# A change to a kernel

A Trainium2 kernel in Tile for eight cores. Each change is traced through the code before it is run; then its result is given, and at the end why.

## The inputs

From the reference program:

~~~python
D_MODEL = 1024
BATCH = 1
SEQ = 512
DEPTH = 1
CHUNK = 64
MIX_WIDTH = D_MODEL
ATTN_WIDTH = MIX_WIDTH // 2
ATTN_HEAD_DIM = 64
ATTN_HEADS = ATTN_WIDTH // ATTN_HEAD_DIM
ATTN_KV_HEADS = max(1, ATTN_HEADS // 4)
ATTN_GROUP = ATTN_HEADS // ATTN_KV_HEADS
WINDOW = 128
WIN_CHUNKS = WINDOW // CHUNK
DN_WIDTH = MIX_WIDTH - ATTN_WIDTH
DN_HEAD_DIM = 128
DN_HEADS = DN_WIDTH // DN_HEAD_DIM
DN_CONV_WIDTH = 4
N_EXPERTS = 32
TOP_K = 4
D_FF = D_MODEL
SWIGLU_LIMIT = 7.0
SWIGLU_ALPHA = 1.702
MOE_BLOCK = 128
NORM_EPS = 1e-6
IN_SIZES = (ATTN_HEADS * ATTN_HEAD_DIM, ATTN_KV_HEADS * ATTN_HEAD_DIM, ATTN_KV_HEADS * ATTN_HEAD_DIM,
            DN_WIDTH, DN_WIDTH, DN_WIDTH, DN_WIDTH, DN_HEADS, DN_HEADS)
IN_WIDTH = sum(IN_SIZES)
IN_SPLITS = tuple(int(s) for s in np.cumsum(IN_SIZES)[:-1])
kernel_name = "hybrid_swa_sink_gdn_moe_block"
~~~

## The kernel

This version passes the check below. Parts that the changes do not touch are left out, as marked.

~~~python
from concourse import mybir, bass
BF = mybir.dt.bfloat16
F = mybir.dt.float32
I32 = mybir.dt.int32
A = mybir.AluOpType
AF = mybir.ActivationFunctionType
X = mybir.AxisListType.X
E8 = ("core_a", "core_b", "hbm")
RG = [list(range(8))]
EPS = 1e-6
C = 128
def input_shard_spec():
    return {
        "expert_w_gate_up": (None, E8, None, None),
        "expert_w_down": (None, E8, None, None),
        "expert_b_gate_up": (None, E8, None),
    }
class Arena:
    def __init__(self, pool, limit):
        self.pool, self.limit, self.held, self.names = pool, limit, [], {}
    def __call__(self, name, shape, dtype, s, e):
        if name in self.names:
            return self.pool.tile(shape, dtype, name=name, tag=name, offset=self.names[name])
        n = 1
        for d in shape[1:]:
            n *= d
        size = -(-n * mybir.dt.size(dtype) // 32) * 32
        self.place(name, size, s, e)
        return self.pool.tile(shape, dtype, name=name, tag=name, offset=self.names[name])
    def place(self, name, size, s, e):
        off = 0
        for o, z, s2, e2 in sorted(self.held):
            if s2 <= e and s <= e2 and o < off + size and off < o + z:
                off = o + z
        assert off + size <= self.limit, (name, off, size, [(q, sum(h[1] for h in self.held if h[2] <= q <= h[3])) for q in range(s, e + 1)])
        self.held.append((off, size, s, e))
        self.names[name] = off
def kernel(tc, ins, outs):
    nc = tc.nc
    V, S, G, T, P = nc.vector, nc.scalar, nc.gpsimd, nc.tensor, nc.sync
# ... lines 41 to 44 left out
    E = mybir.EngineType
    SYNC = mybir.DependencyInfo(mybir.DependencyClass.Sync, mybir.DependencyReason.DATA)
    def merge(gens, until=None):
        while gens:
            for g in list(gens):
                try:
                    next(g)
                except StopIteration:
                    gens.remove(g)
                    if g is until:
                        return
    with tc.sbuf_pool(name="sb", bufs=1) as pool, tc.psum_pool(name="pp", bufs=8) as pp:
        al = Arena(pool, 207 * 1024)
        def ps(dt=F):
            return pp.tile([128, 512] if dt == F else [128, 1024], dt, name="ps", tag="ps")
        spans = {"w00": (0, 60), "w01": (0, 60), "w10": (0, 60), "w11": (0, 52), "w20": (0, 52),
                 "w21": (30, 52), "w02": (30, 60), "w12": (30, 60), "w22": (30, 60)}
        for nm, (s0, e0) in spans.items():
            al.place(nm, 16384, s0, e0)
        for nm, kb, s0 in (
            [("acc", 8, 40), ("S1", 4, 40), ("Sg", 4, 40)]
            + [("y%d_" % e, 2, 40) for e in range(4)]
            + [("sgt%d" % e, 1, 40) for e in range(4)]
            + [("xe0", 2, 40), ("xe1", 2, 40), ("act0", 2, 50), ("act1", 2, 50), ("act2", 2, 50), ("act3", 2, 50), ("ga0", 2, 50), ("ga1", 2, 50), ("eex", 2, 50), ("up", 2, 50)]
        ):
# ... lines 70 to 72 left out
        W = al("W", [128, 8, 648], BF, 0, 10)
# ... lines 74 to 93 left out
        S.dma_start(out=wmix[:], in_=ins["norm_mix_w"][0].rearrange("(p k) -> p k", k=8))
        hd = ap_ // 2
        hf = ap_ % 2
        S.dma_start(out=cw[:, 0:128], in_=cwv[:, bass.ds(hd * 128 + 512, 128)])
        S.dma_start(out=cw[:, 128:256], in_=cwv[:, bass.ds(hd * 128, 128)])
        S.dma_start(out=cw[:, 256:320], in_=cwv[:, bass.ds(hd * 128 + hf * 64 + 1024, 64)])
        S.dma_start(out=cw[:, 320:384], in_=cwv[:, bass.ds(hd * 128 + (1 - hf) * 64 + 1024, 64)])
# ... lines 101 to 106 left out
        P.dma_start(out=W[:, :, 392:520], in_=wv[:, :, bass.ds(hd * 128 + 768, 128)])
        P.dma_start(out=W[:, :, 520:584], in_=wv[:, :, bass.ds(hd * 128 + hf * 64 + 1792, 64)])
        P.dma_start(out=W[:, :, 584:648], in_=wv[:, :, bass.ds(hd * 128 + (1 - hf) * 64 + 1792, 64)])
        P.dma_start(out=W[:, :, 0:64], in_=wv[:, :, bass.ds(sp * 64, 64)])
        P.dma_start(out=W[:, :, 64:128], in_=wv[:, :, bass.ds((sp // 4) * 64 + 512, 64)])
        P.dma_start(out=W[:, :, 256:264], in_=wv[:, :, 2816:2824])
        P.dma_start(out=W[:, :, 128:192], in_=wv[:, :, bass.ds((sp // 4) * 64 + 640, 64)])
        P.dma_start(out=W[:, :, 192:256], in_=wv[:, :, bass.ds(hd * 128 + hf * 64 + 2304, 64)])
        P.dma_start(out=par[:, 0:1], in_=ins["dn_a_log"][0, bass.ds(hd, 1)].partition_broadcast(128))
        P.dma_start(out=par[:, 1:2], in_=ins["dn_dt_bias"][0, bass.ds(hd, 1)].partition_broadcast(128))
        P.dma_start(out=wqk2[:, 0:1], in_=ins["attn_q_norm_w"][0].unsqueeze(1))
        P.dma_start(out=wqk2[:, 1:2], in_=ins["attn_k_norm_w"][0].unsqueeze(1))
        P.dma_start(out=sinks[:], in_=ins["attn_sinks"][0, bass.ds(sp, 1)].partition_broadcast(128))
        P.dma_start(out=onw[:], in_=ins["dn_out_norm_w"][0, bass.ds(hf * 64, 64)].partition_broadcast(128))
        wov = ins["w_out"][0]
        P.dma_start(out=wo[0:64, :, :], in_=wov[0:512, :].rearrange("(r p) n -> p r n", p=64))
        P.dma_start(out=wo[64:128, :, :], in_=wov[512:1024, :].rearrange("(r p) n -> p r n", p=64))
        P.dma_start(out=wr[:], in_=ins["router_w"][0].rearrange("(p k) n -> p k n", k=8))
        P.dma_start(out=wffk[:], in_=ins["norm_ffn_w"][0].rearrange("(p k) -> p k", k=8))
        P.dma_start(out=wffn[:], in_=ins["norm_ffn_w"][0].partition_broadcast(64))
        P.dma_start(out=rb[:], in_=ins["router_b"][0].partition_broadcast(64))
        P.dma_start(out=xo[:], in_=x[0, bass.ds(sp * 64, 64), :])
        P.dma_start(out=bdn[:], in_=ins["expert_b_down"][0])
        P.dma_start(out=bcol[:], in_=ins["expert_b_gate_up"][0].rearrange("e (a p m) -> p (e a) m", a=2, m=8))
        wgu_d, wd_d = ins["expert_w_gate_up"], ins["expert_w_down"]
        wt = {}
        late = ((0, 2), (3, 0), (3, 1), (1, 2), (2, 2), (3, 2))
        def load_w(e, j, after=None):
            wt[e, j] = w = al(("w00", "w01", "w10")[j] if e == 3 else "w%d%d" % (e, j), [128, 8, 1024], BF, 0, 0)
            src = (
                wgu_d[0, e].rearrange("(p k) n -> p k n", k=8)[:, :, j * 1024 : (j + 1) * 1024]
                if j < 2
                else wd_d[0, e].rearrange("(p k) n -> p k n", k=8)
            )
            n = 8 if (e, j) in late else 4
            for q in range(0, 8, n):
                d = P.dma_start(out=w[:, q : q + n, :], in_=src[:, q : q + n, :])
                if after is not None:
                    tc.add_manual_dep(d.ins, after.ins.name, SYNC)
# ... lines 146 to 164 left out
        tk = al("tk", [128, 4, 2], BF, 0, 60)
        iota1 = al("iota1", [128, C], BF, 0, 60)
        V.memset(onesb[:], 1.0)
        V.memset(wz[:], 0.0)
        V.memset(epst[:], EPS)
        V.memset(neg[:], -1e30)
        G.affine_select(out=identb[:], in_=onesb[:], pattern=[[-1, 128]], compare_op=A.is_equal, fill=0.0, base=0, channel_multiplier=1)
        V.memset(onesf[:], 1.0)
        G.affine_select(out=identf[:], in_=onesf[:], pattern=[[-1, 128]], compare_op=A.is_equal, fill=0.0, base=0, channel_multiplier=1)
        G.affine_select(out=sel4[:], in_=onesb[0:4, :].unsqueeze(1).to_broadcast([4, 4, 128]),
                        pattern=[[-1, 4], [0, 128]], compare_op=A.is_equal, fill=0.0, base=0, channel_multiplier=1)
        pads = [al("pad%d" % g, [128, 516], BF, 0, 19) for g in range(3)]
        for g in range(3):
# ... lines 178 to 181 left out
        def late_consts():
            G.affine_select(out=trib[:], in_=onesb[:], pattern=[[1, 128]], compare_op=A.is_gt, fill=0.0, base=0, channel_multiplier=-1)
            for i, n in enumerate((2, 8, 32)):
                b3 = blk[:, i, :].rearrange("p (a b) -> p a b", b=n)
                o3 = onesb[:].rearrange("p (a b) -> p a b", b=n)
                G.affine_select(out=b3, in_=o3, pattern=[[-n, 128 // n], [0, n]], compare_op=A.is_ge, fill=0.0, base=0, channel_multiplier=1)
                G.affine_select(out=b3, in_=b3, pattern=[[n, 128 // n], [0, n]], compare_op=A.is_ge, fill=0.0, base=n - 1, channel_multiplier=-1)
            G.iota(iota_i[:], pattern=[[1, C]], base=1, channel_multiplier=0)
            G.tensor_copy(iota1[:], iota_i[:])
            G.memset(selt[:], 0.0)
            G.iota(tk_i[:, :, 0], pattern=[[0, 4]], base=0, channel_multiplier=4)
# ... lines 193 to 198 left out
        def rsq(o, i, n):
            p = o.shape[0]
            S.activation(o, i, AF.Ln, scale=1.0 / n, bias=epst[0:p, :])
            S.activation(o, o, AF.Exp, scale=-0.5)
        def warm(n):
            pw_ = ps()
            for _ in range(n):
                T.matmul(pw_[:], lhsT=onesb[:], rhs=wz[:], start=True, stop=True)
        def fl(ap):
            return ap.rearrange("p t c -> p (t c)")
        def bc(col4, n):
            return col4.unsqueeze(2).to_broadcast([col4.shape[0], 4, n])
        man = tc.manual_schedule(engines={E.PE, E.Activation, E.DVE, E.Pool})
        man.__enter__()
        vp = nc.vector.partition_id()
# ... lines 214 to 223 left out
        def wscale(eng, c0, c1):
            eng.tensor_tensor(Wp[:, :, c0:c1], W[:, :, c0:c1], wmix[:].unsqueeze(2).to_broadcast([128, 8, c1 - c0]), A.mult)
        pts = []
        for t in range(4):
            pt = ps(BF)
            pts.append(pt)
            for k in range(8):
                T.transpose(pt[:, 128 * k : 128 * (k + 1)], xk[:, t, k, :], identb[:])
        def evac(eng, t):
            eng(xT[:, :, 128 * t : 128 * (t + 1)], pts[t][:].rearrange("p (k f) -> p k f", k=8))
        def ssq(t):
            if t != 1:
                S.activation(junk[:], x_sb[:, t, :], AF.Square, accum_out=ss[:, t : t + 1])
            else:
                V.scalar_tensor_tensor(out=junk2[:], in0=x_sb[:, t, :], scalar=1.0, in1=x_sb[:, t, :], op0=A.mult, op1=A.mult, accum_out=ss[:, t : t + 1])
        ssq(0)
        evac(V.tensor_copy, 0)
        ssq(1)
        evac(S.copy, 1)
        ssq(2)
        evac(V.tensor_copy, 2)
# ... lines 245 to 253 left out
        def rowbc(dst, cols, mask=None):
            for t in range(4):
                d = dst[:, 128 * t : 128 * (t + 1)]
                T.matmul(d, lhsT=cols[:, t : t + 1].to_broadcast([128, 128]), rhs=identf[:], start=True, stop=mask is None)
                if mask is not None:
                    T.matmul(d, lhsT=identb[:], rhs=mask[:], start=False, stop=True)
        diag = al("diag", [128, 3, 4, 128], BF, 0, 19)
        pcs = []
        for j in range(4):
            pc = ps()
            pcs.append(pc)
            T.matmul(pc[:, 0:384], lhsT=sel4[:, j, :], rhs=cw[:], start=True, stop=True)
        for j in range(4):
# ... lines 267 to 270 left out
        def proj(g):
            c0 = 264 + 128 * g
            pg = ps()
            pgs.append(pg)
            for k in range(8):
                T.matmul(pg[:], lhsT=Wp[:, k, c0 : c0 + 128], rhs=xT[:, k, :], start=(k == 0), stop=(k == 7))
        def pad_(g):
            V.tensor_tensor(pads[g][:, 3:515], pgs[g][:], Rb[:], A.mult)
        def conv(g):
            pc = ps()
            for j in range(4):
                T.matmul(pc[:], lhsT=diag[:, g, j, :], rhs=pads[g][:, j : j + 512], start=(j == 0), stop=(j == 3))
            S.activation(fT[g][:], pc[:], AF.Silu)
# ... lines 284 to 291 left out
        def attn_norm(t):
            qk = tok[:, t, 0:128]
            sqa = al("sqa%d" % (t % 2), [128, 128], F, 10, 29)
            s2 = ssa[:, 2 * t : 2 * t + 2]
            V.tensor_tensor(sqa[:], qk, qk, A.mult)
            V.tensor_reduce(s2, sqa[:].rearrange("p (a d) -> p a d", a=2), axis=X, op=A.add)
            rsq(s2, s2, 64)
            V.tensor_tensor(qkn[:, t, :].rearrange("p (a d) -> p a d", a=2), qk.rearrange("p (a d) -> p a d", a=2), s2.unsqueeze(2).to_broadcast([128, 2, 64]), A.mult)
        def attn_tr(t):
            if t % 2 == 0:
                aps.append(ps())
            pq = aps[-1]
            c = 128 * (t % 2)
            T.transpose(pq[0:64, c : c + 128], qkn[:, t, 0:64], identf[:])
            T.transpose(pq[0:64, 256 + c : 384 + c], qkn[:, t, 64:128], identf[:])
            if t % 2:
                hl = slice(128 * (t - 1), 128 * (t + 1))
                V.tensor_scalar(aq[:, hl], pq[0:64, 0:256], wqk[:], None, A.mult)
                S.copy(ak[:, hl], pq[0:64, 256:512])
        def tokp(t):
            pt = ps()
            for k in range(8):
                lh = xT[:, k, 128 * t : 128 * (t + 1)]
                T.matmul(pt[:, 0:264], lhsT=lh, rhs=Wp[:, k, 0:264], start=(k == 0), stop=(k == 7), skip_group_check=True)
                if k < 7:
                    T.matmul(pt[:, 0:128], lhsT=lh, rhs=wlo[:, k, :], start=False, stop=False, skip_group_check=True)
                if k == 6:
                    lh7 = xT[:, 7, 128 * t : 128 * (t + 1)]
                    T.matmul(pt[:, 0:128], lhsT=lh7, rhs=wlo[:, 7, :], start=False, stop=False, skip_group_check=True)
            S.activation(tok[:, t, :], pt[:, 0:264], AF.Copy, scale=rs[:, t : t + 1])
        pr = ps()
        proj(0)
        rowbc(pr, rs)
        S.copy(Rb[:], pr[:])
        proj(1)
        pad_(0)
# ... lines 328 to 363 left out
        for t in range(4):
            tl = slice(128 * t, 128 * (t + 1))
            T.transpose(pk[:, tl], kT[:, tl], identb[:])
            T.transpose(pv[:, tl], vT[:, tl], identb[:])
# ... lines 368 to 386 left out
        def decay():
            for t in range(4):
                tl = slice(128 * t, 128 * (t + 1))
                T.matmul(pkk[:, tl], lhsT=kT[:, tl], rhs=kT[:, tl], start=True, stop=True)
                T.matmul(pqk[:, tl], lhsT=kT[:, tl], rhs=qT[:, tl], start=True, stop=True)
            y = al("y", [128, 2, 4], F, 10, 29)
            y1 = al("y1", [128, 2, 4], F, 10, 29)
            V.tensor_scalar(y[:, 0, :], tok[:, :, bass.ds(vh + 256, 1)].rearrange("p t o -> p (t o)"), -1.0, None, A.mult)
            V.tensor_scalar(y[:, 1, :], tok[:, :, bass.ds(vh + 260, 1)].rearrange("p t o -> p (t o)"), par3[:, 1:2], None, A.add)
            V.scalar_tensor_tensor(out=y1[:], in0=y[:], scalar=-1.0, in1=y[:], op0=A.mult, op1=A.min)
            S.activation(y1[:], y1[:], AF.Exp)
            S.activation(y1[:], y1[:], AF.Ln, bias=1.0)
            warm(3)
            yield
            warm(7)
            V.scalar_tensor_tensor(out=y1[:], in0=y[:], scalar=0.0, in1=y1[:], op0=A.max, op1=A.add)
            pG = ps()
            T.matmul(pG[:, 0:4], lhsT=trile[:], rhs=y1[:, 1, :], start=True, stop=True)
            T.matmul(pG[:, 4:8], lhsT=onesf[:], rhs=y1[:, 1, :], start=True, stop=True)
            tmp = al("tmp", [128, 3, 4], F, 10, 29)
            V.scalar_tensor_tensor(out=tmp[:, 0, :], in0=lnn[:, 0:4], scalar=-0.5, in1=y1[:, 0, :], op0=A.mult, op1=A.subtract)
            V.tensor_scalar(tmp[:, 1, :], lnn[:, 4:8], -0.5, -2.4260151319598084, A.mult, A.add)
            V.tensor_scalar(tmp[:, 2, :], lnn[:, 0:4], -0.5, None, A.mult)
            V.tensor_scalar(lnb, y1[:, 0, :], -1.0, None, A.mult)
            yield
            nA = par3[:, 2:3]
            warm(3)
            V.scalar_tensor_tensor(out=rowA, in0=pG[:, 0:4], scalar=nA, in1=tmp[:, 0, :], op0=A.mult, op1=A.add)
            V.scalar_tensor_tensor(out=colS, in0=pG[:, 0:4], scalar=par3[:, 0:1], in1=tmp[:, 2, :], op0=A.mult, op1=A.add)
            V.scalar_tensor_tensor(out=rowQ, in0=pG[:, 0:4], scalar=nA, in1=tmp[:, 1, :], op0=A.mult, op1=A.add)
            V.tensor_scalar(Gt, pG[:, 4:8], nA, None, A.mult)
            V.tensor_tensor(kend, colS, Gt, A.add)
            prA = ps()
            rowbc(prA, rowA, negS)
            warm(3)
            for t in range(4):
                tl = slice(128 * t, 128 * (t + 1))
                S.activation(dA[:, tl], prA[:, tl], AF.Exp, bias=colS[:, t : t + 1])
            yield
            S.activation(ecol[:], col[:, 0:5, :], AF.Exp)
            warm(2)
        def late_decay():
# ... lines 429 to 435 left out
            for t in range(4):
                tl = slice(128 * t, 128 * (t + 1))
                S.activation(dQ[:, tl], prQ[:, tl], AF.Exp, bias=colS[:, t : t + 1])
                if t == 1:
# ... lines 440 to 444 left out
        def newt(n):
            return al(n, [128, 2, 128], BF, 20, 29)
        def mm2(p, lh, rh, first=True, last=True):
            for i in range(2):
                T.matmul(p[:, 128 * i : 128 * (i + 1)], lhsT=lh[:, i, :], rhs=rh[:, i, :], start=first and (last or i == 0), stop=last, skip_group_check=True)
        def mmi(p, rh):
            T.matmul(p[:, 0:256], lhsT=identb[:], rhs=fl(rh), start=False, stop=False, skip_group_check=True)
        def solve(h):
            hl = slice(256 * h, 256 * h + 256)
            ts = slice(2 * h, 2 * h + 2)
            V.tensor_tensor(fl(Br[:, ts, :]), pkk[:, hl], dA[:, hl], A.mult)
            def msk(eng, dst, i):
                eng.tensor_tensor(dst, Br[:, ts, :], mB[:, i, :].unsqueeze(1).to_broadcast([128, 2, 128]), A.mult)
            msk(V, X0[:, ts, :], 0)
            V.tensor_tensor(X0[:, ts, :], X0[:, ts, :], identb[:].unsqueeze(1).to_broadcast([128, 2, 128]), A.add)
            msk(V, Bl[:, 0, ts, :], 1)
            msk(G, Bl[:, 1, ts, :], 2)
            msk(G, Bl[:, 2, ts, :], 3)
            py = ps(BF)
            xx = X0[:, 2 * h : 2 * h + 2, :]
            for i in range(2):
                T.transpose(py[:, 128 * i : 128 * (i + 1)], xx[:, i, :], identb[:])
            yy = newt("Y0%d" % h)
            S.copy(fl(yy[:]), py[:, 0:256])
            yy = yy[:]
            yield
            for lv in range(3):
# ... lines 472 to 475 left out
                mm2(p1, yy, bb)
                S.activation(fl(nt[:]), p2[:, 0:256], AF.Copy, scale=-1.0)
                V.tensor_copy(fl(n1[:]), p1[:, 0:256])
                yield
                qt, z = newt("qt%d" % h), newt("z%d" % h)
                pz, p3 = ps(), ps()
                mm2(pz, nt, xx, True, False)
                mmi(pz, xx)
                mm2(p3, n1, nt)
                V.tensor_copy(fl(z[:]), pz[:, 0:256])
                S.activation(fl(qt[:]), p3[:, 0:256], AF.Copy, scale=-1.0)
                if lv < 2:
                    p5 = ps()
                    mm2(p5, xx, nt, True, False)
                    mmi(p5, yy)
                yield
                xn = newt("xn%d%d" % (lv, h))
                mm2(pz, qt, z, False, True)
                V.tensor_copy(fl(xn[:]), pz[:, 0:256])
                if lv < 2:
                    yn = newt("yn%d%d" % (lv, h))
                    mm2(p5, z, qt, False, True)
                    S.copy(fl(yn[:]), p5[:, 0:256])
                    yy = yn[:]
                xx = xn[:]
# ... lines 501 to 504 left out
        def attention():
# ... lines 506 to 517 left out
            for t in range(4):
# ... lines 519 to 521 left out
                if t:
                    T.matmul(psc[0:64, b + 64 : b + 128], lhsT=aq[:, b : b + 64], rhs=ak[:, b - 64 : b], start=True, stop=True)
                else:
                    T.matmul(psc[0:64, 64:128], lhsT=onesf[0:1, 0:64], rhs=neg[:], start=True, stop=True)
            yield
            am = al("am", [128, 4, 4], F, 20, 29)
            mx, nm, sm, es = am[:, 0, :], am[:, 1, :], am[:, 2, :], am[:, 3, :]
            V.tensor_reduce(mx, psc[:].rearrange("p (t k) -> p t k", t=4), axis=X, op=A.max)
            V.tensor_scalar(mx, mx, 0.125, snk[:], A.mult, A.max)
            V.tensor_scalar(nm, mx, -1.0, None, A.mult)
            yield
            Pb = al("Pb", [128, 4, 128], BF, 20, 29)
            for t in range(4):
                S.activation(Pb[:, t, :], psc[:, 128 * t : 128 * (t + 1)], AF.Exp, scale=0.125, bias=nm[:, t : t + 1], accum_out=sm[:, t : t + 1])
                if t == 1:
                    yield
            S.activation(es, nm, AF.Exp, bias=snk[:])
            yield
            V.tensor_add(sm, sm, es)
# ... lines 541 to 544 left out
            PT = al("PT", [128, 4, 128], BF, 20, 29)
            S.copy(fl(PT[:]), pPT[:, 0:512])
            yield
            pO = ps()
# ... lines 549 to 555 left out
        def ogate():
# ... lines 557 to 559 left out
            z4 = tok[:, :, 192:256]
            G.tensor_scalar(ez[:], z4, -80.0, None, A.max)
            G.tensor_tensor(gz[:], z4, onw[:].unsqueeze(1).to_broadcast([128, 4, 64]), A.mult)
            yield
            yield
            S.activation(ez[:], ez[:], AF.Exp, scale=-1.0)
            yield
            S.activation(ez[:], ez[:], AF.Ln, bias=1.0)
            yield
            S.activation(ez[:], ez[:], AF.Exp, scale=-1.0)
            G.tensor_tensor(gz[:], gz[:], ez[:], A.mult)
        gd, ga_ = decay(), attention()
        live = [gd, ga_]
        merge(live, gd)
        live = [solve(0), solve(1), late_decay()] + live + [ogate()]
# ... lines 575 to 597 left out
        for t in range(1, 4):
            T.matmul(pw[:, 128 * t : 128 * (t + 1)], lhsT=kw[:, t, :], rhs=xts[t], start=True, stop=True)
        S.activation(fl(wnn[:]), pw[:, 128:512], AF.Copy, scale=-1.0)
        usb = al("usb", [128, 3, 128], F, 20, 29)
        S.copy(fl(usb[:]), pu[:, 128:512])
        snd = al("snd", [128, 8, 64], BF, 20, 29)
        sndv = snd[:].rearrange("p s f -> p (s f)")
        ptr = ps(BF)
        def finish(t0, t1):
            tt = slice(t0, t1)
            o = orr[:, tt]
            rsq(o, o, 128)
            V.tensor_tensor(gz[:, tt, :], osb[:, tt, 0:64], gz[:, tt, :], A.mult)
            V.tensor_tensor(cat[:, tt, 64:128], gz[:, tt, :], o.unsqueeze(2).to_broadcast([128, t1 - t0, 64]), A.mult)
        def flip(t0, t1):
            for t in range(t0, t1):
                T.transpose(ptr[:, 128 * t : 128 * (t + 1)], cat[:, t, :], identb[:])
            S.copy(sndv[:, 128 * t0 : 128 * t1], ptr[:, 128 * t0 : 128 * t1])
        for t in range(4):
            tl = slice(128 * t, 128 * (t + 1))
            po = ps()
            if t:
                pv_ = ps()
                T.matmul(pv_[:, 0:128], lhsT=wnn[:, t - 1, :], rhs=Sb[:], start=True, stop=True)
                T.matmul(po[:, 128:256], lhsT=qT[:, tl], rhs=Sb[:], start=True, stop=True)
                warm(1 if t < 3 else 3)
                vn = al("vn%d" % t, [128, 128], BF, 20, 29)
                V.tensor_tensor(vn[:], pv_[:, 0:128], usb[:, t - 1, :], A.add)
                qs = al("qs%d" % t, [128, 128], F, 20, 29)
                S.activation(qs[:], po[:, 128:256], AF.Copy, scale=eq[:, t : t + 1])
            if t < 3:
                pS = ps()
                T.matmul(pS[:, 0:128], lhsT=ke[:, t, :], rhs=vn[:], start=True, stop=True)
                Sbn = al("Sb%d" % t, [128, 128], BF, 20, 29)
                if t == 0:
                    V.tensor_copy(Sbn[:], pS[:, 0:128])
                else:
                    V.scalar_tensor_tensor(out=Sbn[:], in0=Sf[:], scalar=egl[:, t : t + 1], in1=pS[:, 0:128], op0=A.mult, op1=A.add)
                if t < 2:
                    Sfn = al("Sf%d" % t, [128, 128], F, 20, 29)
                    if t == 0:
                        S.copy(Sfn[:], pS[:, 0:128])
                    else:
                        V.scalar_tensor_tensor(out=Sfn[:], in0=Sf[:], scalar=egl[:, t : t + 1], in1=pS[:, 0:128], op0=A.mult, op1=A.add)
                    Sf = Sfn
            T.matmul(po[:, 0:128], lhsT=intra[:, t, :], rhs=vn[:], start=True, stop=True)
# ... lines 644 to 647 left out
            if t:
                V.tensor_tensor(osb[:, t, :], po[:, 0:128], qs[:], A.add)
            else:
                S.copy(osb[:, t, :], po[:, 0:128])
            S.activation(junkb[:, 128 * t : 128 * t + 128], osb[:, t, :], AF.Square, accum_out=orr[:, t : t + 1])
            if t < 3:
# ... lines 654 to 660 left out
        for k in range(8):
            T.matmul(pmT[k // 4][:, 64 * (k % 4) : 64 * (k % 4) + 64], lhsT=xov[:, k, :], rhs=identb[0:64, 0:64], start=(k % 4 == 0), stop=False, skip_group_check=True)
        warm(4)
        bcf = al("bcf", [128, 4, 2, 8], F, 30, 60)
        V.tensor_copy(bcf[:, :, 0, :], bcol[:].rearrange("p (e a) m -> p e a m", a=2)[:, :, 0, :])
        V.tensor_scalar(bcf[:, :, 1, :], bcol[:].rearrange("p (e a) m -> p e a m", a=2)[:, :, 1, :], 1.0, None, A.add)
        wrf = al("wrf", [128, 8, 32], F, 20, 39)
        V.tensor_tensor(wrf[:], wr[:], wffk[:].unsqueeze(2).to_broadcast([128, 8, 32]), A.mult)
# ... lines 669 to 681 left out
        def wout(k):
            g = k // 4
            for r in range(8):
                mm = T.matmul(pmT[g][:, 64 * (k % 4) : 64 * (k % 4) + 64], lhsT=wov_[:, r, k, :], rhs=rcv[:, r, :], start=False, stop=(r == 7), skip_group_check=True)
            if k % 4 == 3:
                V.tensor_copy(hT[:, 4 * g : 4 * g + 4, :].rearrange("p k f -> p (k f)"), pmT[g][:, 0:256])
                S.activation(sqT[:, 256 * g : 256 * g + 256], pmT[g][:, 0:256], AF.Square)
            return mm
        def sums(g):
            for k in range(4 * g, 4 * g + 4):
                T.matmul(plg[0:64, 0:32], lhsT=hT[:, k, :], rhs=wrf[:, k, :], start=(k == 0), stop=(k == 7))
            for k in range(4 * g, 4 * g + 4):
                T.matmul(prs[0:64, 0:1], lhsT=sqT[:, 64 * k : 64 * k + 64], rhs=onesb[:, 0:1], start=(k == 0), stop=(k == 7))
        def tokmaj(g):
            for k in range(4):
                T.transpose(pth[g][0:64, 128 * k : 128 * k + 128], hT[:, 4 * g + k, :], identf[:])
# ... lines 698 to 706 left out
        load_w(2, 1, after=first)
# ... lines 708 to 715 left out
        gg = pgt_
        S.activation(hw[:], pth[0][0:64, :], AF.Copy, scale=rs2[:])
        G.tensor_tensor(pay[0][:], hw[:], wfp[:, 0:512], A.mult)
        V.scalar_tensor_tensor(out=lg[:, 0:32], in0=plg[0:64, 0:32], scalar=rs2[:], in1=rb[:], op0=A.mult, op1=A.add)
        V.max(out=m8[:], in_=lg[:, 0:32])
        V.tensor_scalar(gt[:, 0:1], m8[:, 0:1], -1.0, None, A.mult)
        S.activation(eg[:], lg[:, 0:32], AF.Exp, bias=gt[:, 0:1])
        V.memset(m8[:, 4:8], -3e38)
        V.match_replace(out=mr[:], in_to_replace=m8[:], in_values=lg[:], imm_value=3e38)
        V.scalar_tensor_tensor(out=eg[:], in0=mr[:, 0:32], scalar=3e38, in1=eg[:], op0=A.is_equal, op1=A.mult, accum_out=gt[:, 1:2])
        V.reciprocal(gt[:, 1:2], gt[:, 1:2])
        V.tensor_scalar(pgt_[:], eg[:], gt[:, 1:2], None, A.mult)
        V.scalar_tensor_tensor(out=pay[1][:], in0=pth[1][0:64, :], scalar=rs2[:], in1=wfp[:, 512:1024], op0=A.mult, op1=A.mult)
        for dst, src, i in ((gat_[:], pgt_[:], 1), (hn[0][:], pay[0][:], 2), (hn[1][:], pay[1][:], 3)):
            inc = cc.remote_dma_broadcast_einops(
                dst, src.rearrange_multi_partition("(p t) f -> p t f", t=4), remote_sem=cc.sems[i], repeat="R p t f -> S (R p) t f"
            )
            cc.wait_inc(cc.sems[i], inc, acquire=[dst])
# ... lines 734 to 736 left out
        gT = al("gT", [32, 64], BF, 40, 45)
        S.copy(gT[:], pgt[0:32, 0:64])
        S.preload_act_table_set("sigmoid_and_others")
        warm(3)
        Gm = gat_[:, :, bass.ds(vp * 4, 4)]
        M = al("M", [128, 4, 4], BF, 40, 60)
        V.tensor_scalar(M[:], Gm, 0.0, None, A.is_gt)
        ppos = ps()
        pp3 = ppos[:, 0:16].rearrange("p (t e) -> p t e", t=4)
        for t in range(4):
            T.matmul(pp3, lhsT=trib[:], rhs=M[:, t, :].unsqueeze(1).to_broadcast([128, 4, 4]), start=(t == 0), stop=False, skip_group_check=True)
        for t in range(3):
            T.matmul(pp3[:, t + 1 : 4, :], lhsT=identb[:], rhs=M[:, t, :].unsqueeze(1).to_broadcast([128, 3 - t, 4]), start=False, stop=(t == 2), skip_group_check=True)
        pos = al("pos", [128, 4, 4], F, 40, 60)
        V.scalar_tensor_tensor(out=pos[:], in0=pp3, scalar=1.0, in1=M[:], op0=A.add, op1=A.mult)
        Gmf = al("Gmf", [128, 4, 4], F, 40, 60)
        V.tensor_copy(Gmf[:], Gm)
        warm(2)
        S1 = al("S1", [128, 4, 4, C], BF, 40, 60)
        Sg = al("Sg", [128, 4, 4, C], BF, 40, 60)
        def slots(e):
            for t in range(4):
                G.tensor_scalar(Sg[:, e, t, :], iota1[:], pos[:, t, e : e + 1], Gmf[:, t, e : e + 1], A.is_equal, A.mult)
        slots(0)
        for e in range(4):
            for t in range(4):
                V.tensor_scalar(S1[:, e, t, :], iota1[:], pos[:, t, e : e + 1], None, A.is_equal)
        acc = al("acc", [128, 4, 1024], BF, 40, 60)
        xes = [al("xe%d" % i, [128, 8, C], BF, 40, 60) for i in range(2)]
        acts = [al("act%d" % i, [128, 8, C], BF, 50, 60) for i in range(4)]
        SgT = [al("sgt%d" % e, [C, 4, 128], BF, 40, 60) for e in range(4)]
        Y = [al("y%d_" % e, [C, 1024], BF, 50, 60) for e in range(4)]
        gas = [al("ga%d" % j, [128, 4 * C], F, 50, 60) for j in range(2)]
        ex, up = al("eex", [128, 4 * C], F, 50, 60), al("up", [128, 4 * C], F, 50, 60)
        hn_d = nc.dram_tensor("hn_d", [512, 1024], BF)
        for i in range(2):
            P.dma_start(out=hn_d[:, 512 * i : 512 * i + 512].rearrange("(q t) f -> q t f", t=4), in_=hn[i][:])
        xg = Y
        idx = al("idx", [128, 4], I32, 40, 60)
        def flip_x(e, xe):
            px = ps(BF)
            v = xg[e][:].rearrange("c (k f) -> c k f", k=8)
            for k in range(8):
                T.transpose(px[:, 128 * k : 128 * (k + 1)], v[:, k, :], identb[:])
            n = 4 * C
            V.tensor_copy(xe[:, 0:4, :].rearrange("p k c -> p (k c)"), px[:, 0:n])
            S.copy(xe[:, 4:8, :].rearrange("p k c -> p (k c)"), px[:, n : 2 * n])
        def gather(e, xe, rows=lambda k, t: hn[k // 4][:, t, 128 * (k % 4) : 128 * (k % 4) + 128]):
            for hh in range(2):
                px = ps()
                for k in range(4):
                    for t in range(4):
                        mm = T.matmul(px[:, C * k : C * (k + 1)], lhsT=rows(4 * hh + k, t), rhs=S1[:, e, t, :], start=(t == 0), stop=(t == 3))
                (S.copy if hh else V.tensor_copy)(xe[:, 4 * hh : 4 * hh + 4, :].rearrange("p k c -> p (k c)"), px[:, 0 : 4 * C])
            return mm
        def gate_up(e, w, xe, act, between=lambda: None):
            wgv = w[0][:].rearrange("p k (f m) -> p k m f", m=8)
            wuv = w[1][:].rearrange("p k (f m) -> p k m f", m=8)
            for j in range(2):
                if j:
                    between()
                pgu = []
                for wv_ in (wgv, wuv):
                    pg = ps()
                    for m in range(4):
                        for k in range(8):
                            T.matmul(pg[:, C * m : C * (m + 1)], lhsT=wv_[:, k, 4 * j + m, :], rhs=xe[:, k, :], start=(k == 0), stop=(k == 7))
                    pgu.append(pg)
                ga = gas[j]
                for m in range(4):
                    cl = slice(C * m, C * m + C)
                    V.tensor_scalar(ga[:, cl], pgu[0][:, cl], bcf[:, e, 0, 4 * j + m : 4 * j + m + 1], 7.0, A.add, A.min)
                S.activation(ex[:], ga[:], AF.Sigmoid, scale=1.702)
                for m in range(4):
                    cl = slice(C * m, C * m + C)
                    V.tensor_scalar(up[:, cl], pgu[1][:, cl], bcf[:, e, 1, 4 * j + m : 4 * j + m + 1], -6.0, A.add, A.max)
                V.tensor_tensor(ga[:], ga[:], ex[:], A.mult)
                V.scalar_tensor_tensor(out=act[:, 4 * j : 4 * j + 4, :].rearrange("p m c -> p (m c)"), in0=up[:], scalar=8.0, in1=ga[:], op0=A.min, op1=A.mult)
        def flip_sg(e, sgt):
            pst = ps(BF)
            for t in range(4):
                T.transpose(pst[0:C, 128 * t : 128 * (t + 1)], Sg[:, e, t, :], identb[:])
            S.copy(sgt[:].rearrange("p t c -> p (t c)"), pst[0:C, 0:512])
        def down(wd, act, y):
            py = [ps(), ps()]
            for mh in range(2):
                for hh in range(2):
                    for m in range(4 * mh, 4 * mh + 4):
                        T.matmul(py[hh][0:C, :], lhsT=act[:, m, :], rhs=wd[:, m, 512 * hh : 512 * hh + 512], start=(m == 0), stop=(m == 7))
            for hh in range(2):
                c = 512 * hh
                S.copy(y[:, c : c + 256], py[hh][0:C, 0:256])
                V.tensor_copy(y[:, c + 256 : c + 512], py[hh][0:C, 256:512])
        def scatter(sgt, y):
            for hh in range(2):
                sl = slice(512 * hh, 512 * hh + 512)
                for t in range(4):
                    pz = ps()
                    T.matmul(pz[:], lhsT=sgt[:, t, :], rhs=y[:, sl], start=True, stop=True)
                    V.tensor_tensor(acc[:, t, sl], pz[:], acc[:, t, sl], A.add)
        g0 = gather(0, xes[0])
        pcn = ps()
        for t in range(4):
            T.matmul(pcn[0:1, 0:4], lhsT=onesb[:, 0:1], rhs=M[:, t, :], start=(t == 0), stop=(t == 3))
        cmax = al("cmax", [1, 1], F, 40, 60)
        more = al("more", [1, 1], I32, 40, 60)
        V.tensor_reduce(cmax[:], pcn[0:1, 0:4], axis=X, op=A.max)
        V.tensor_scalar(more[:], cmax[:], float(C), None, A.is_gt)
        pix = ps()
        for e in range(1, 4):
            for t in range(4):
                T.matmul(pix[:, 2 * e : 2 * e + 2], lhsT=S1[:, e, t, :], rhs=tk[:, t, :], start=(e == 1 and t == 0), stop=(e == 3 and t == 3), skip_group_check=True)
        pid = al("pid", [128, 8], F, 40, 60)
        V.tensor_copy(pid[:, 2:8], pix[:, 2:8])
        pi3 = pid[:].rearrange("p (e u) -> p e u", u=2)
        V.tensor_tensor(idx[:, 1:4], pi3[:, 1:4, 0], pi3[:, 1:4, 1], A.add)
        pbs = [ps(), ps()]
        for hh in range(2):
            T.matmul(pbs[hh][0:64, :], lhsT=gT[:], rhs=bdn[:, 512 * hh : 512 * hh + 512], start=True, stop=True)
        id16 = al("id16", [128, 16], F, 40, 45)
        V.tensor_reduce(id16[:], identb[:].rearrange("q (r p) -> q p r", p=16), axis=X, op=A.add)
        for t in range(4):
            V.tensor_copy(selt[:].rearrange("q t (p u) -> q t p u", u=4)[:, t, :, t], id16[:])
        for i in range(2):
            S.copy(hres[:].rearrange("p (f k) -> p k f", k=8)[:, 4 * i : 4 * i + 4, :], pth[i][0:64, :].rearrange("p (k f) -> p k f", k=4))
        for hh in range(2):
            sl = slice(512 * hh, 512 * hh + 512)
            V.tensor_tensor(hres[:, sl], pbs[hh][0:64, :], hres[:, sl], A.add)
        for e in range(1, 4):
            g1 = G.indirect_dma_start(xg[e][:], None, hn_d[:, :], bass.IndirectOffsetOnAxis(ap=idx[:, e : e + 1], axis=0))
            if e == 1:
                g0 = g1
        for e in range(1, 4):
            slots(e)
        G.memset(acc[:], 0.0)
        man.__exit__(None, None, None)
        load_w(0, 2, after=g0)
        def flips(e):
            if e < 3:
                flip_x(e + 1, xes[(e + 1) % 2])
            flip_sg(e, SgT[e])
        for e in range(3):
            gate_up(e, [wt[e, 0], wt[e, 1]], xes[e % 2], acts[e], lambda: flips(e))
            if e == 0:
                load_w(3, 0, after=g0)
                load_w(3, 1, after=g0)
                load_w(1, 2, after=g0)
                load_w(2, 2, after=g0)
            if e == 1:
                load_w(3, 2)
        man = tc.manual_schedule(engines={E.PE, E.Activation, E.DVE, E.Pool})
        man.__enter__()
        gate_up(3, [wt[3, 0], wt[3, 1]], xes[1], acts[3], lambda: flips(3))
        cols = [(0, 512), (512, 768), (768, 1024)]
        np_ = len(cols)
        part = [al("part%d" % i, [128, 4, h - l], BF, 53, 60) for i, (l, h) in enumerate(cols)]
        inb = [al("inb%d" % i, [128, 4, h - l], BF, 53, 60) for i, (l, h) in enumerate(cols)]
        fin = [al("fin%d" % i, [64, h - l], BF, 53, 60) for i, (l, h) in enumerate(cols)]
        gat = [al("gat%d" % i, [64, 8, h - l], BF, 53, 60) for i, (l, h) in enumerate(cols)]
        def dn(q, e):
            l, h = cols[q]
            py = ps()
            for m in range(8):
                T.matmul(py[0:C, 0 : h - l], lhsT=acts[e][:, m, :], rhs=wt[e, 2][:, m, l:h], start=(m == 0), stop=(m == 7))
            mid = (h - l) // 2
            S.copy(Y[e][:, l : l + mid], py[0:C, 0:mid])
            V.tensor_copy(Y[e][:, l + mid : h], py[0:C, mid : h - l])
        _, (m_,) = nc.values_load_multi_w_load_instructions(
            more[:], engines=[E.PE, E.Activation, E.DVE, E.SP, E.Pool], min_val=0, max_val=1, skip_runtime_bounds_check_because="a comparison's 0 or 1"
        )
        over = {E.PE: m_, E.Activation: m_, E.DVE: m_, E.SP: m_}
        dn(0, 0)
        with tc.If(m_ == 1, preferred_fallthrough_block=False) as cmp:
            if True:
                osg = S1[0:C, 1, :, :]
                oact = S1[:, 2:4, :, :].rearrange("p a t c -> p (a t) c") if C == 128 else acts[0][:]
                hnx = al("w00", [128, 8, 1024], BF, 0, 0)
                P.dma_start(out=hnx[:, 0:4, :], in_=hn_d[:, :].rearrange("(q t) f -> q t f", t=4))
                for p in range(1, 512 // C):
                    for o in range(4):
                        ws = []
                        for j, nm in enumerate(("w11", "w20", "w21")):
                            w = al(nm, [128, 8, 1024], BF, 0, 0)
                            ws.append(w)
                            src = (
                                wgu_d[0, o].rearrange("(p k) n -> p k n", k=8)[:, :, j * 1024 : (j + 1) * 1024]
                                if j < 2
                                else wd_d[0, o].rearrange("(p k) n -> p k n", k=8)
                            )
                            P.dma_start(out=w[:], in_=src)
                        for t in range(4):
                            V.tensor_scalar(S1[:, 0, t, :], iota1[:], float(C * p), pos[:, t, o : o + 1], A.add, A.is_equal)
                            V.tensor_scalar(Sg[:, 0, t, :], S1[:, 0, t, :], Gmf[:, t, o : o + 1], None, A.mult)
                        gather(0, xes[0], lambda k, t: hnx[:, t, 128 * k : 128 * k + 128])
                        gate_up(o, ws, xes[0], oact)
                        flip_sg(0, osg)
                        down(ws[2], oact, Y[1])
                        scatter(osg, Y[1])
        dn(0, 1)
        def scat(q):
            l, h = cols[q]
            for t in range(4):
                pz = ps()
                for e in range(4):
                    T.matmul(pz[:, 0 : h - l], lhsT=SgT[e][:, t, :], rhs=Y[e][:, l:h], start=(e == 0), stop=(e == 3))
                V.tensor_tensor(part[q][:, t, :], pz[:, 0 : h - l], acc[:, t, l:h], A.add)
        col_ = tc.collective(replica_groups=RG, shared_outs=[u[:] for u in inb + gat], sems=2 * np_)
        cc = col_.__enter__()
        def send(q):
            inc = cc.remote_dma_broadcast_einops(inb[q][:], part[q][:], remote_sem=cc.sems[q], rearrange="R (S p) t n -> S (R p) t n")
            cc.wait_inc(cc.sems[q], inc, acquire=[inb[q][:]])
        def owner(q):
            l, h = cols[q]
            pz = ps()
            for t in range(4):
                T.matmul(pz[0:64, 0 : h - l], lhsT=selt[:, t, :], rhs=inb[q][:, t, :], start=(t == 0), stop=(t == 3))
            V.tensor_tensor(fin[q][:], pz[0:64, 0 : h - l], hres[:, l:h], A.add)
            inc = cc.remote_dma_broadcast_einops(gat[q][:], fin[q][:], remote_sem=cc.sems[np_ + q], repeat="R p f -> S p R f")
            cc.wait_inc(cc.sems[np_ + q], inc, acquire=[gat[q][:]])
            P.dma_start(out=out[0].rearrange("(r p) d -> p r d", p=64)[:, :, l:h], in_=gat[q][:])
        for q, e in ((0, 2), (1, 0), (0, 3), (1, 1)):
            dn(q, e)
        scat(0)
        send(0)
        for q, e in ((1, 2), (1, 3), (2, 0)):
            dn(q, e)
        owner(0)
        scat(1)
        send(1)
        for e in range(1, 4):
            dn(2, e)
        owner(1)
        scat(2)
        send(2)
        owner(2)
        col_.__exit__(None, None, None)
        man.__exit__(None, None, None)
~~~

## The check

Each version is built for the chip and then run in the instruction-level simulator with its race detector on. The run must end, and the outputs must be finite and agree with the reference within bounds. A version can fail by a data race, a semaphore race, a deadlock, NaN or inf, wrong values, a read of memory that it has not written, or a refusal by the build. The simulator fills memory that was never written with NaN and refuses most reads of bytes that still belong to an earlier tile. Tile gives a tile its slot at its first write; tiles of one tag take their slots in the order in which the code first writes them, while other ready work may be reordered; a deadlock over slots is found when the kernel is built.

## Change 1, to the kernel above

~~~diff
--- before.py
+++ after.py
@@ -817,16 +817,6 @@
             for t in range(4):
                 T.transpose(pst[0:C, 128 * t : 128 * (t + 1)], Sg[:, e, t, :], identb[:])
             S.copy(sgt[:].rearrange("p t c -> p (t c)"), pst[0:C, 0:512])
-        def down(wd, act, y):
-            py = [ps(), ps()]
-            for mh in range(2):
-                for hh in range(2):
-                    for m in range(4 * mh, 4 * mh + 4):
-                        T.matmul(py[hh][0:C, :], lhsT=act[:, m, :], rhs=wd[:, m, 512 * hh : 512 * hh + 512], start=(m == 0), stop=(m == 7))
-            for hh in range(2):
-                c = 512 * hh
-                S.copy(y[:, c : c + 256], py[hh][0:C, 0:256])
-                V.tensor_copy(y[:, c + 256 : c + 512], py[hh][0:C, 256:512])
         def scatter(sgt, y):
             for hh in range(2):
                 sl = slice(512 * hh, 512 * hh + 512)
@@ -904,33 +894,57 @@
         _, (m_,) = nc.values_load_multi_w_load_instructions(
             more[:], engines=[E.PE, E.Activation, E.DVE, E.SP, E.Pool], min_val=0, max_val=1, skip_runtime_bounds_check_because="a comparison's 0 or 1"
         )
-        over = {E.PE: m_, E.Activation: m_, E.DVE: m_, E.SP: m_}
         dn(0, 0)
-        with tc.If(m_ == 1, preferred_fallthrough_block=False) as cmp:
-            if True:
-                osg = S1[0:C, 1, :, :]
-                oact = S1[:, 2:4, :, :].rearrange("p a t c -> p (a t) c") if C == 128 else acts[0][:]
-                hnx = al("w00", [128, 8, 1024], BF, 0, 0)
-                P.dma_start(out=hnx[:, 0:4, :], in_=hn_d[:, :].rearrange("(q t) f -> q t f", t=4))
-                for p in range(1, 512 // C):
-                    for o in range(4):
-                        ws = []
-                        for j, nm in enumerate(("w11", "w20", "w21")):
-                            w = al(nm, [128, 8, 1024], BF, 0, 0)
-                            ws.append(w)
-                            src = (
-                                wgu_d[0, o].rearrange("(p k) n -> p k n", k=8)[:, :, j * 1024 : (j + 1) * 1024]
-                                if j < 2
-                                else wd_d[0, o].rearrange("(p k) n -> p k n", k=8)
-                            )
-                            P.dma_start(out=w[:], in_=src)
-                        for t in range(4):
-                            V.tensor_scalar(S1[:, 0, t, :], iota1[:], float(C * p), pos[:, t, o : o + 1], A.add, A.is_equal)
-                            V.tensor_scalar(Sg[:, 0, t, :], S1[:, 0, t, :], Gmf[:, t, o : o + 1], None, A.mult)
-                        gather(0, xes[0], lambda k, t: hnx[:, t, 128 * k : 128 * k + 128])
-                        gate_up(o, ws, xes[0], oact)
-                        flip_sg(0, osg)
-                        down(ws[2], oact, Y[1])
+        with tc.If(m_ == 1, preferred_fallthrough_block=False):
+            osg = S1[0:C, 1, :, :]
+            oact = S1[:, 2:4, :, :].rearrange("p a t c -> p (a t) c")
+            hnx, wg, wu, wdn = (al(nm, [128, 8, 1024], BF, 0, 0) for nm in ("w00", "w11", "w20", "w21"))
+            bq = al("bq", [128, 4], BF, 53, 60)
+            bqf = al("bqf", [128, 4], F, 53, 60)
+            guv = wgu_d[0].rearrange("e (p k) (a q n) -> e q a p k n", k=8, a=2, q=4)
+            dnv = wd_d[0].rearrange("e (q p c) n -> e q p c n", q=4, c=2)
+            bv = ins["expert_b_gate_up"][0].rearrange("e (a q p c) -> e q a p c", a=2, q=4, c=2)
+            P.dma_start(out=hnx[:, 0:4, :], in_=hn_d[:, :].rearrange("(q t) f -> q t f", t=4))
+            with tc.For_i(1, 512 // C, 1):
+                V.tensor_scalar(pos[:], pos[:], -float(C), None, A.add)
+                with tc.For_i(0, 4, 1) as o:
+                    for t in range(4):
+                        V.tensor_scalar(S1[:, 0, t, :], iota1[:], pos[:, t, bass.ds(o, 1)], None, A.is_equal)
+                        V.tensor_scalar(Sg[:, 0, t, :], S1[:, 0, t, :], Gmf[:, t, bass.ds(o, 1)], None, A.mult)
+                    gather(0, xes[0], lambda k, t: hnx[:, t, 128 * k : 128 * k + 128])
+                    flip_sg(0, osg)
+                    with tc.For_i(0, 4, 1) as q:
+                        for a_, w in ((0, wg), (1, wu)):
+                            P.dma_start(out=w[:, :, 0:256], in_=guv[bass.ds(o, 1), bass.ds(q, 1), a_].rearrange("e q p k n -> (e q p) k n"))
+                            P.dma_start(out=bq[:, 2 * a_ : 2 * a_ + 2], in_=bv[bass.ds(o, 1), bass.ds(q, 1), a_].rearrange("e q p c -> (e q p) c"))
+                        P.dma_start(out=wdn[:, 0:2, :], in_=dnv[bass.ds(o, 1), bass.ds(q, 1)].rearrange("e q p c n -> (e q p) c n"))
+                        V.tensor_copy(bqf[:, 0:2], bq[:, 0:2])
+                        V.tensor_scalar(bqf[:, 2:4], bq[:, 2:4], 1.0, None, A.add)
+                        pg = ps()
+                        for a_, w in ((0, wg), (1, wu)):
+                            for c in range(2):
+                                for k in range(8):
+                                    T.matmul(
+                                        pg[:, C * (2 * a_ + c) : C * (2 * a_ + c + 1)],
+                                        lhsT=w[:, k, c:256:2],
+                                        rhs=xes[0][:, k, :],
+                                        start=(k == 0),
+                                        stop=(k == 7),
+                                    )
+                        ga = gas[0]
+                        for c in range(2):
+                            cl, cu = slice(C * c, C * c + C), slice(C * c + 2 * C, C * c + 3 * C)
+                            V.tensor_scalar(ga[:, cl], pg[:, cl], bqf[:, c : c + 1], 7.0, A.add, A.min)
+                            V.tensor_scalar(up[:, cl], pg[:, cu], bqf[:, 2 + c : 3 + c], -6.0, A.add, A.max)
+                        h2 = slice(0, 2 * C)
+                        S.activation(ex[:, h2], ga[:, h2], AF.Sigmoid, scale=1.702)
+                        V.tensor_tensor(ga[:, h2], ga[:, h2], ex[:, h2], A.mult)
+                        V.scalar_tensor_tensor(out=oact[:, 0:2, :].rearrange("p m c -> p (m c)"), in0=up[:, h2], scalar=8.0, in1=ga[:, h2], op0=A.min, op1=A.mult)
+                        py = [ps(), ps()]
+                        for hh in range(2):
+                            for c in range(2):
+                                T.matmul(py[hh][0:C, :], lhsT=oact[:, c, :], rhs=wdn[:, c, 512 * hh : 512 * hh + 512], start=(c == 0), stop=(c == 1))
+                            S.copy(Y[1][:, 512 * hh : 512 * hh + 512], py[hh][0:C, :])
                         scatter(osg, Y[1])
         dn(0, 1)
         def scat(q):
~~~

### Trace

1. Hunks in order.
- Hunk 1 removes `down`. Its only printed caller was the old overflow body.
- Hunk 2 removes `over` and replaces the unrolled overflow body with three nested `tc.For_i`: trips 1..3 (`512 // C` = 4), then `o` 0..3, then `q` 0..3. It reuses the names `w00`, `w11`, `w20`, `w21` once each, and adds `bq` ([128,4] bf16) and `bqf` ([128,4] fp32) with span (53, 60). It adds three DRAM views, rewrites `pos` in place, and takes one `pg` bank, two `py` banks and the `scatter` banks of tag `ps` per inner trip. `gas[0]`, `ex`, `up`, `S1`, `Sg` and `Y[1]` are reused.

2. Removed code. `over` has no printed reader, and `down` is no longer called. The waits that go with them are the ones on the removed matmuls and copies, all inside the old block. Closed.

3. Views and indices. The gate/up columns are 2048 = 2·4·256, so `n` is 256, which matches `w[:, :, 0:256]`. The bias view has 2·4·128·2 = 2048 elements, so column `256q + 2p + c` lands on partition p, element c. `lhsT=w[:, k, c:256:2]` yields 128 columns, 2p + c, which agrees. Down rows are `256q + 2p + c` in `(q p c)`, 4·128·2 = 1024, and `oact[:, c, :]` carries the same feature. For q = 0, 2 and 3 the covered features are 0..255, 512..767 and 768..1023, so the sum over q is complete. `hnx[:, 0:4, :]` gives four rows per partition, the t index of `gather`.

4. Does the in-place `pos` keep the old meaning? The old test was `iota1 + C*p == pos`; the new one is `iota1 == pos - C*p` after p subtractions. Trips give offsets 128, 256 and 384. An unselected token starts at 0 and becomes -128, never in 1..128. Nothing printed after the block reads `pos`. The values agree.

5. PSUM. `pg` holds 4·128 fp32 = 2048 bytes, one bank. Its four column groups run one after another, each finished before the next `start`. By the Trainium skill a starting matmul clears bits and not data, so finished columns survive. `py[hh][0:C, :]` is 512 fp32, also one bank. Per trip, `pg`, two `py` and eight `pz` pass through 8 slots in order, and each has a printed reader before the next need. No fault here.

6. Operand rules. VectorE reads PSUM with one tensor input in `V.tensor_scalar(ga[:, cl], pg[:, cl], ...)`; the scalar is a [P,1] SBUF pointer, which the skill allows. Matmul operands are bf16. `S.copy` writes bf16 to SBUF. The DMAs are between DRAM and SBUF and do not cast. GpSimd computes nothing inside the block.

7. New names: where do `bq` and `bqf` lie? `Arena.place` is first fit over both bytes and spans. The first placements are the `spans` entries, 16384 bytes each: `w00` at 0, `w01` at 16384, `w10` at 32768, `w11` at 49152, `w20` at 65536, `w21` at 81920, `w02` at 98304, `w12` and `w22` after that. `w00`, `w01` and `w10` last to 60. `w11`, `w20` and `w21` end at 52.

8. Anything held in 53..60 therefore begins its search at 49152. Nothing whose span started earlier can be there and still be live: `w11` and `w20` cover 0..52, and `w21` covers 30..52. The printed placements beginning at 53 are, in bytes:
- `part`: 4096 + 2048 + 2048 = 8192, to 57344
- `inb`: 8192, to 65536
- `fin`: 1024 + 512 + 512 = 2048, to 67584
- `gat`: 8192 + 4096 + 4096 = 16384, to 83968

All of them are laid before the `tc.If`.

9. `bq` takes 8 bytes, rounded to 32, at 83968. `bqf` takes 16, rounded to 32, at 84000. The assertion against the limit passes easily. Both addresses lie in `w21`, bytes 81920..98303. Is `w21` in use at that time? `wdn` is `al("w21", ...)` in this same block. The arena believes `w21` ends at 52, yet the block revives it while giving the new names span (53, 60).

10. Do the bytes used overlap, beyond the reservations? `wdn[:, 0:2, :]` is 2·1024 bf16 = 4096 bytes, 81920..86015. Row c = 1 starts at 81920 + 2048 = 83968, exactly `bq`; `bqf` sits 32 bytes further in the same row. So `wdn[:, 1, 0:4]` and `bq` share addresses, and so do `wdn[:, 1, 16:24]` and `bqf`. The old block escaped because it placed no new name at 53, and `part` to `gat` are first written after it.

11. First inner trip. `P.dma_start(out=bq[...])` is the first write of `bq`, which takes its bytes. Next, `P.dma_start(out=wdn[:, 0:2, :], ...)` is the first write of `wdn`, which needs bytes that `bq` owns. `wdn` must wait for the release of `bq`, which follows all its accesses, among them `V.tensor_copy(bqf[:, 0:2], bq[:, 0:2])` and the add.

12. Could the `wdn` load just be delayed past the readers of `bq` and `bqf`? `pg` and `ga` do not need `wdn`, but the copy that reads `bq` first writes `bqf`, also in `w21`, after the `wdn` load in the code, and so comes behind that load. The tiles are made once, outside the loops, and trip q = 1 writes `bq` again while `wdn` is the same tile. `wdn` is required in every trip by `T.matmul(py[hh][0:C, :], lhsT=oact[:, c, :], rhs=wdn[:, c, ...])`. The release wait and the body wait on each other. It is a cycle over slots, found at build even if no expert exceeds 128 tokens and the block never runs.

13. Or could the second trip touch bytes held by `wdn`, a stale-tile access? The cycle is the more direct reading of the slot rule.

14. Remaining places. `w00` was last read by `gate_up(3, ...)`, before the block. `osg` and `oact` reuse `S1` parts whose gathers are done. The dynamic scalars `pos[:, t, bass.ds(o, 1)]` are [128,1].

15. Forecast: the arithmetic and shapes hold, but `bq` and `bqf` are placed inside the live down-projection tile `wdn`. The build is expected to find a deadlock over those slots; a stale-tile access is the second possibility.

Verdict before the run: it deadlocks (chance of passing: 10 in 100).

### Result

The version deadlocked.

~~~text
concourse.bass_interp.DeadlockException: Deadlock detected!
Tile w21_2060 (needed by I-2155, InstDMACopy from kernel.py::920) is waiting for a slot of tag 'w21' (without tag= or offset=, a tile's tag is its name) of pool 'sb' (bufs=1); live tiles on the bytes of that tag's free slots: bq_2061.
If tiles on the same bytes must be live at the same time, give one of them other bytes, for example with offset= or a larger ring window.
Core 0, ins I-2156, InstTensorCopy from kernel.py::921 deadlocked waiting for instruction I-2155, InstDMACopy from kernel.py::920 to start in instruction I-2156
Core 0, ins I-2157, InstTensorScalarPtr from kernel.py::922 deadlocked waiting for instruction I-2156, InstTensorCopy from kernel.py::921 to start in instruction I-2157
Core 0, ins I-2191, InstTensorScalarPtr from kernel.py::937 deadlocked waiting for instruction I-2156, InstTensorCopy from kernel.py::921 to complete in instruction I-2191
Core 0, ins I-2191, InstTensorScalarPtr from kernel.py::937 deadlocked waiting for instruction I-2157, InstTensorScalarPtr from kernel.py::922 to start in instruction I-2191
Core 0, ins I-2192, InstTensorScalarPtr from kernel.py::938 deadlocked waiting for instruction I-2157, InstTensorScalarPtr from kernel.py::922 to complete in instruction I-2192
Core 0, ins I-2192, InstTensorScalarPtr from kernel.py::938 deadlocked waiting for instruction I-2191, InstTensorScalarPtr from kernel.py::937 to start in instruction I-2192
Core 0, ins I-2193, InstTensorScalarPtr from kernel.py::937 deadlocked waiting for instruction I-2156, InstTensorCopy from kernel.py::921 to complete in instruction I-2193
Core 0, ins I-2193, InstTensorScalarPtr from kernel.py::937 deadlocked waiting for instruction I-2192, InstTensorScalarPtr from kernel.py::938 to start in instruction I-2193
Core 0, ins I-2193, InstTensorScalarPtr from kernel.py::937 deadlocked waiting for instruction I-2191, InstTensorScalarPtr from kernel.py::937 to start in instruction I-2193
[cut]
~~~

## Trying a fix

Steps 7 to 12 already found this. The message's waiting tile `w21_2060` is `wdn`, and I-2155 is its load at line 920. The live `bq_2061` lies at byte 83968, inside `w21`, and the copy I-2156 queues behind that load. The biases need bytes that coexist with all four weight buffers.

~~~diff
--- before.py
+++ after.py
@@ -900,6 +900,6 @@
             oact = S1[:, 2:4, :, :].rearrange("p a t c -> p (a t) c")
             hnx, wg, wu, wdn = (al(nm, [128, 8, 1024], BF, 0, 0) for nm in ("w00", "w11", "w20", "w21"))
-            bq = al("bq", [128, 4], BF, 53, 60)
-            bqf = al("bqf", [128, 4], F, 53, 60)
+            bq = wdn[:, 2, 0:4]
+            bqf = gas[1][:, 0:4]
             guv = wgu_d[0].rearrange("e (p k) (a q n) -> e q a p k n", k=8, a=2, q=4)
             dnv = wd_d[0].rearrange("e (q p c) n -> e q p c n", q=4, c=2)
~~~

Row 2 of `wdn` starts at byte 86016, just past the 4096 bytes loaded for the weights, and `gas[1]` is idle after `gate_up(3, ...)`. Both views belong to tiles that may live together, so no slot is disputed and no space is added. Later `part` to `gat` still wait for the block. The risk is a fault that the deadlock hid in the nested loops, their dynamic DMA views or the PSUM rotation across trips, none of which has yet run. Chance of passing: 72 in 100.

The patched version passed the check.

The run confirms that moving both biases cures this fault; the patched version was not run on a chip. It adds no wait on the load by design and keeps the whole change. The cause's "all four weight buffers" is wrong: `hnx` holds token rows, so three hold weights. The pass does not show that an input reached the overflow branch. The spans of `w11` to `w21` remain short, though no other printed tile needs mending.

## Why change 1 failed

The deciding rule is that a tile gets its slot at its first write and holds those bytes until its last use; the check's text gives the first half and the message shows the second. `Arena.place` compares declared spans only, and the block revives `w21` after its declared end.

Before the change the block placed no new name there. `part` to `gat` also lie over the reused weights, but they are first written after the block, when the reused buffers can be released. The build stops over the slots, before there is a program for a chip.

On a chip. The build stops while the instructions are being ordered, so no program exists and nothing reaches a chip.

The trace in hindsight. The forecast before the first run was right. Steps 7 to 10 decided it, and a recount gives the same offsets. Step 12 closes the cycle through the copy that reads `bq`, and the start-order edge in the message puts that reader of `bq` behind the load, so the cycle closes without a second trip. Step 13's doubt is settled: the slot wait came first. Step 8 leaned on the left-out lines placing nothing else from 53 on, and the live `bq_2061` under `w21` agrees with it. Step 3 lists only q = 0, 2 and 3, which would leave features 256..511 out; its conclusion holds because q = 1 covers them. Step 6's "do not cast" rests on DRAM dtypes that are not printed; the build of the patched version raised no complaint there.

To carry over. When a change adds a tile whose declared lifetime starts after an old buffer's declared end, check whether that old name is reused while the new tile is live, and compute the offsets: an arena that packs by declared spans cannot see the revival.
